# A change to a kernel

A Trainium2 kernel in raw Bass. Each change is traced through the code before it is run; then its result is given, and at the end why.

## The inputs

From the reference program:

~~~python
D_MODEL = 1024
BATCH = 1
SEQ = 1024
DEPTH = 2
GRID_W = 64
CTX_LEN = 256
ATT_HEADS = 8
ATT_KV_HEADS = 2
ATT_HEAD_DIM = 64
ATT_WIDTH = ATT_HEADS * ATT_HEAD_DIM
KV_WIDTH = ATT_KV_HEADS * ATT_HEAD_DIM
WINDOW = 128
BLOCK = 128
ROPE_BASE = 10000.0
M_HEADS = 4
M_HEAD_DIM = 128
M_WIDTH = M_HEADS * M_HEAD_DIM
CONV_K = 5
CHUNK = 128
N_DIR = 2
MIX_WIDTH = ATT_WIDTH + M_WIDTH
EPS = 1e-6
SPLIT_SIZES = (ATT_WIDTH, KV_WIDTH, KV_WIDTH, ATT_WIDTH, M_WIDTH, M_WIDTH, M_WIDTH, M_WIDTH, M_WIDTH, N_DIR * M_HEADS, N_DIR * M_HEADS)
IN_COLS = 2 * ATT_WIDTH + 2 * KV_WIDTH + 5 * M_WIDTH + 2 * N_DIR * M_HEADS
DEPTH_2 = 1
MIX_WIDTH_2 = D_MODEL
N_MIXERS = 4
GROUP_WIDTH = MIX_WIDTH_2 // N_MIXERS
ATT_HEADS_2 = 4
ATT_VDIM = GROUP_WIDTH // ATT_HEADS_2
ATT_QK = ATT_VDIM // 2
Q_BLOCK = 128
CONV_WIDTH = 31
CONV_GROUPS = 4
FNET_GROUPS = 4
SGU_CHUNK = 128
SGU_GROUPS = 4
D_FF = 4 * D_MODEL
A_COLS = 3 * GROUP_WIDTH
B_COLS = 2 * GROUP_WIDTH
C_COLS = GROUP_WIDTH
def setup_inputs(seed=0):
    out = dict(first_inputs(seed))
    for name, value in second_inputs(seed + 1).items():
        if name != "x":
            out[name + "_2"] = value
    return out
def setup_inputs(seed=0):
    import zlib
    import numpy as np
    out = dict(_drawn_inputs(seed))
    spreads = {}
    factors = {'norm_g': 4.315, 'conv_b': 24.695, 'sink': 8.0, 'head_g': 5.747}
    for name, (base, spread) in spreads.items():
        noise = np.random.default_rng([zlib.crc32(name.encode()), seed]).standard_normal(out[name].shape)
        drawn = base * np.exp(spread * noise) if base else spread * noise
        out[name] = __import__('jax').numpy.asarray(drawn.astype(out[name].dtype))
    for name, factor in factors.items():
        out[name] = (out[name] * factor).astype(out[name].dtype)
    return out
~~~

## The kernel

This version passes the check below. Parts that the changes do not touch are left out, as marked.

~~~python
from contextlib import ExitStack
import numpy as np
import concourse.bass as bass
from concourse import mybir
F32 = mybir.dt.float32
BF16 = mybir.dt.bfloat16
F16 = mybir.dt.float16
F32R = mybir.dt.float32r
ACT = mybir.ActivationFunctionType
ALU = mybir.AluOpType
AX_X = mybir.AxisListType.X
P = 128
D_MODEL = 1024
KT = D_MODEL // P
SEQ, CTX = 1024, 256
NX, NC = SEQ // P, CTX // P
NTOK = SEQ + CTX
NTILE = NX + NC
DEPTH = 2
HEADS, KV, DH = 8, 2, 64
MH, MD = 4, 128
MW = MH * MD
# ... lines 23 to 28 left out
TM_WIDTH = (MW, MW, 3 * MD, MD + P + 4 * MH)
# ... lines 30 to 40 left out
LN_KSCALE = float(-0.5 * np.log(MD))
# ... lines 42 to 121 left out
def host_layout(inputs):
# ... lines 123 to 153 left out
    for w in i["w_in"]:
        aq, ak, av, az, mq, mk, mv, mo, mz, mi, mf, _ = np.split(w, cut, 1)
        for kept, m in zip(w_tm, (mz, mo, mv[:, 0:3 * MD], np.concatenate([mv[:, 3 * MD:], av, mi, mf], 1))):
# ... lines 157 to 162 left out
    heads = i["w_out"][:, 0:HEADS * DH].reshape(DEPTH, KV, HEADS // KV, DH, D_MODEL).transpose(0, 2, 1, 3, 4)
    paired = np.concatenate([heads.reshape(DEPTH, HEADS * DH, D_MODEL), i["w_out"][:, HEADS * DH:]], 1)
    o["w_out"] = np.stack([rows(w) for w in paired])
# ... lines 166 to 170 left out
    o["w_out2"] = np.stack([rows(b) for b in np.split(two["w_out"], 2, 1)])
# ... lines 172 to 189 left out
def build(nc, A, out):
    with ExitStack() as ctx:
# ... lines 192 to 227 left out
        XH, XL, V_TM, TW, TS = 0, 10240, 20480, 22016, 38400
        QT, KR, CST, ROWS, TRIG, ROPE, ACC = 26112, 31232, 33920, 36504, 39064, 41112, 42904
# ... lines 230 to 289 left out
        c_state = part(XL + 5120, 2 * MH, MD + 1)
# ... lines 291 to 294 left out
        qk_ring = [[part(TW + 2048 * d + 1024 * u, 2 * MH, P) for u in range(2)] for d in range(2)]
        mv_ring = [[part(CST + 384 + 1032 * d + 516 * u, MH, MD + 1) for u in range(2)] for d in range(2)]
        w_out, w_out_lo = apart("w_out_raw", QT, KT, D_MODEL), rounded("w_out_lo", QT, KT, D_MODEL)
# ... lines 298 to 408 left out
        mv_dram = [dram(f"mv_{l}", [NTILE, P, MH, MD]) for l in range(DEPTH)]
        mqk_dram = [dram(f"mqk_{l}", [NTILE, P, 2 * MH, P]) for l in range(DEPTH)]
        inv_dram = [dram(f"inv_{l}", [NTILE, HEADS, P]) for l in range(DEPTH)]
        az_dram = [dram(f"az_{l}", [4, P, NTILE, P]) for l in range(DEPTH)]
        x_dram = [A["xall"]] + [dram(f"x_{l + 1}", [NTILE, P, D_MODEL]) for l in range(DEPTH)]
        def layer_tiles(l):
            return NTILE if l < DEPTH - 1 else NX
# ... lines 416 to 429 left out
        def first_block_layer(l, block, sems):
# ... lines 431 to 452 left out
            ada_after = ada_sems("after", 2) if l < DEPTH - 1 else None
# ... lines 454 to 461 left out
            m_ld = [[sem(f"m_ld{d}{u}") for u in range(2)] for d in range(2)]
# ... lines 463 to 465 left out
            ft_az_st = sem_per_slot("ft_az_st")
# ... lines 467 to 475 left out
            a_sink, a_sink_e, a_inv, a_spread, a_gated, a_out = [sem_per_layer(n) for n in (
                "a_sink", "a_sink_e", "a_inv", "a_spread", "a_gated", "a_out")]
            a_inv_out, a_inv_in = sem("a_inv_out"), sem("a_inv_in")
            by_dma = min(NX, layer_tiles(l) - 1)
            a_qh, a_kh, a_kl, a_k, a_t2 = [sem_per_layer(n) for n in ("a_qh", "a_kh", "a_kl", "a_k", "a_t2")]
            a_chain, a_fin = {l: Chain(sem("a_chain"))}, {l: Chain(sem("a_fin"))}
            m_s, m_k, m_m, m_w, m_y, m_d, m_kw, m_qs, m_p, m_num, m_del, m_c, m_h, m_init = [sem_per_layer(n) for n in (
                "m_s", "m_k", "m_m", "m_w", "m_y", "m_d", "m_kw", "m_qs", "m_p", "m_num", "m_del", "m_c", "m_h", "m_init")]
# ... lines 484 to 486 left out
            p_w, p_fg = sem_per_layer("p_w"), sem_per_layer("p_fg") if l == DEPTH - 1 else None
# ... lines 488 to 494 left out
            def query_blocks(body):
                nt = layer_tiles(l)
# ... lines 497 to 500 left out
            def tm_products():
                made = []
                for b in range(4):
                    for t in range(NTILE if b >= 2 else layer_tiles(l)):
# ... lines 505 to 511 left out
            def mlstm_steps(step, ctx_outputs):
                for j in range(NTILE):
                    tiles = (NX + j, NTILE - 1 - j) if j < NC else (j - NC, NX - 1 - (j - NC))
                    after = None if j == NTILE - 1 else NX + j + 1 if j < NC - 1 else j + 1 - NC
                    step(j, tiles, ctx_outputs or j >= NC, after, ctx_outputs or j >= NC - 1)
# ... lines 517 to 520 left out
            def _(sp):
                if l == 0:
                    for view, name in CONSTS:
                        sp.dma_start(view, A[name]).then_inc(const_ld, 16)
                def load_main(of, s, bufs, k):
# ... lines 526 to 528 left out
                    sp.dma_start(bufs[k % n], A["w_ada"][of, k][:, 0:2 * D_MODEL]).then_inc(s["ld"][k % n], 16)
                def load_gate(of, s, bufs, k):
                    sp.wait_ge(s["use"], KT + max(0, k - 1))
                    sp.dma_start(bufs[k % 2], A["w_ada"][of, k][:, 2 * D_MODEL:]).then_inc(s["ld"][k % 2], 16)
# ... lines 533 to 536 left out
                def load_first_tm(of, n):
                    at = slice(2 * n, 2 * n + 2)
                    sp.dma_start(tm_raw[0][:, at, :], A["w_tm0"][of][:, at, :]).then_inc(tm_w0[n], 16)
                def modulation():
                    if l == 0:
                        for t in range(3):
                            load_x(l, t)
                        sp.dma_start(ada_first[2], A["b_ada"][l]).then_inc(ada_own["b_ld"], 16)
# ... lines 545 to 551 left out
                def norm_tm(l):
# ... lines 553 to 556 left out
                    sp.dma_start(tm_raw[1], A["w_tm1"][l]).then_inc(tm_w[1], 16)
                    for t in range(6, NTILE):
                        load_x(l, t)
                    targets = (lambda t: (z_dram[l][t], MW), lambda t: (o_dram[l][t], MW),
                               lambda t: (mv_dram[l][t, :, 0:3, :].rearrange("p h d -> p (h d)"), 3 * MD),
                               lambda t: (mv_dram[l][t, :, 3, :], MD))
# ... lines 563 to 568 left out
                    for i, (b, t) in enumerate(made):
                        if t == 0 and b in (1, 2):
                            sp.wait_ge(tm_mm, i)
                            sp.dma_start(tm_raw[b + 1], A[f"w_tm{b + 1}"][l]).then_inc(tm_w[b + 1], 16)
                        if l == 0 and b == 1 and t < KT:
                            load_gate(l, ada_own, ada_first[1], t)
                        if t == 0 and b == 3:
                            sp.wait_ge(tm_mm, i)
                            for n in (1, 2):
                                sp.dma_start(ft_raw[n % 2], A["w_ft"][l, n - 1]).then_inc(ft_w[l][n % 2], 16)
                        if i >= 3:
                            store(i - 3, *made[i - 3])
                    for i in range(TM_ALL - 3, TM_ALL):
                        store(i, *made[i])
                def swap_halves(l, n):
                    sp.wait_ge(ft_ev[l], n + 1)
                    for at in range(0, P, 16):
                        to = at + 16 if at % 32 == 0 else at - 16
                        sp.dma_start(rope_b[n % 2][to:to + 16, :], cst[n % 2][at:at + 16, 0:SEQ]).then_inc(ft_swap[l][n % 2], 16)
                def ft(l):
                    sp.wait_ge(nt_tr, tile_no(l, NTILE))
                    sp.dma_start(cos_t, A["cos"]).then_inc(ft_trig[l], 16)
                    sp.dma_start(sin_t, A["sin"]).then_inc(ft_trig[l], 16)
                    sp.dma_start(wmask, A["wmask"].bitcast(BF16).rearrange("p b e k -> p b (e k)")).then_inc(a_mask[l], 16)
                    for n in range(3, F_TILES):
                        sp.wait_ge(ft_mm[l], n - 1)
                        sp.dma_start(ft_raw[n % 2], A["w_ft"][l, n - 1]).then_inc(ft_w[l][n % 2], 16)
                        if n - 2 < N_K + 5:
                            swap_halves(l, n - 2)
                def attention(l):
                    nt = layer_tiles(l)
                    for u in range(2):
                        sp.wait_ge(ft_az_st[l][u], 16 * 2)
                    def load_az(b, u):
                        sp.dma_start(az_st[u], az_dram[l][:, :, b, :].rearrange("j p n -> p j n")).then_inc(a_az[l][u], 16)
                    load_az(0, 0)
                    load_az(1, 1)
                    sp.wait_ge(g_cols[l], 4)
                    sp.dma_start(sel_raw[0:100, :, :], A["sel_hl"]).then_inc(m_sel_ld, 16)
                    for b in range(by_dma):
                        u = b % 2
                        sp.wait_ge(a_inv[l], b + 1)
                        if b > 0:
                            sp.wait_ge(a_inv_in, 32 * b)
                        sp.dma_start(inv_dram[l][b].rearrange("h p -> p h"), recip[:, u, :],
                                     allow_slow_non_contiguous=True).then_inc(a_inv_out, 16)
                        if b >= 2:
                            sp.wait_ge(a_out[l], b - 1)
                        sp.wait_ge(a_inv_out, 16 * b + 16)
                        for g in range(KV):
                            row = inv_dram[l][b, g:HEADS:KV].unsqueeze(0).to_broadcast([DH, 4, P])
                            sp.dma_start(inv_st[u][g * DH:(g + 1) * DH, :, :], row).then_inc(a_inv_in, 16)
# ... lines 621 to 642 stand in the diff
                    if l == DEPTH - 1:
                        sp.dma_start(final_g, A["final_g"]).then_inc(p_fg[l], 16)
                    sp.wait_ge(m_h[l], 2 * nt)
                    sp.wait_ge(m_del[l], 2 * NTILE)
                    sp.wait_ge(m_w[l], 2 * nt)
                    def load(t, u):
                        sp.dma_start(o_in[u], o_dram[l][t]).then_inc(p_o[l][u], 16)
                        sp.dma_start(z_in[u], z_dram[l][t]).then_inc(p_z[l][u], 16)
                    def load_in(t, u):
                        sp.dma_start(x_in[u], x_dram[l][t]).then_inc(p_x[l][u], 16)
                    def store(t, u):
                        sp.wait_ge(p_new[l], t + 1) if l == 0 else sp.wait_ge(f_x, t + 1)
                        sp.dma_start(x_dram[l + 1][t], x_new[l][u]).then_inc(p_store[u], 16)
                    def next_loads(t, u):
                        sp.wait_ge(p_hz[l], t + 1)
                        load(t + 2, u)
                    for t in range(2):
                        load(t, t)
                        load_in(t, t)
                    if l < DEPTH - 1:
                        sp.dma_start(ada_next[2], A["b_ada"][l + 1]).then_inc(ada_after["b_ld"], 16)
                        sp.wait_ge(p_first, 1)
                        for k in range(2):
                            load_main(l + 1, ada_after, ada_next[0], k)
                    next_loads(0, 0)
                    next_loads(1, 1)
                    for t in range(nt):
                        if t + 4 < nt:
                            next_loads(t + 2, t % 2)
                        if leads and t == nt - 1:
                            sp.wait_ge(p_mm[l], nt)
                            sp.wait_ge(nt_tr, tile_no(l + 1, 3))
                            for n in range(4):
                                load_first_tm(l + 1, n)
                        store(t, t % 2)
                        if t + 2 < nt:
                            load_in(t + 2, t % 2)
                        if l < DEPTH - 1 and 1 <= t < 4:
                            for k in (2 * t, 2 * t + 1):
                                load_main(l + 1, ada_after, ada_next[0], k)
                        if l < DEPTH - 1 and 4 <= t < 8:
                            for k in (2 * t - 8, 2 * t - 7):
                                load_gate(l + 1, ada_after, ada_next[1], k)
                        if leads and t == 6:
# ... lines 687 to 694 left out
                        if l == DEPTH - 1 and t == 2:
                            sp.wait_ge(p_first, 1)
                            sp.dma_start(uv_raw, A["w_uv2"]).then_inc(next_ld, 16)
                            sp.dma_start(g_row, A["norm1_g"]).then_inc(next_ld, 16)
# ... lines 699 to 709 left out
                mlstm(l)
                output(l)
            @block.tensor
            def _(pe):
# ... lines 714 to 786 left out
                def ft(l):
                    nt = layer_tiles(l)
# ... lines 789 to 829 left out
                def attention(l):
# ... lines 831 to 849 left out
                    def turn(s, h, n_win):
                        pe.wait_ge(a_e[l], s + 1)
                        n = 0
                        for bank, tiles, copied, done in zip((4, 5), turned(n_win), (a_t_dve, a_t_act), (a_t, a_t2)):
                            if not isinstance(s, int) or s > 0:
                                pe.wait_ge(copied[l], s)
                            for at in range(tiles):
                                mm = pe.transpose(ps[:, bank, at * P:(at + 1) * P], prob[h % 2][:, n * P:(n + 1) * P], ident[:, :])
                                n += 1
                            mm.then_inc(done[l], 1)
                    def values(b, j, n_win):
                        pe.wait_ge(a_t_act[l], HEADS * b + 2 * j + 2)
                        pe.wait_ge(a_t_dve[l], HEADS * b + 2 * j + 2)
                        n_all = (n_win + CTX) // P
                        for n in range(n_all):
                            tile = b + n if n < n_win // P else NX + 2 + n - n_win // P
                            for g in range(KV):
                                mm = pe.matmul(ps[DH * g:DH * (g + 1), 6, P * j:P * (j + 1)], v_tm[:, tile, g * DH:(g + 1) * DH],
                                               prob_t[j % 2][g][:, n, :], start=n == 0, stop=n == n_all - 1)
                        mm.then_inc(a_pv[l], 1)
                    def spread_inverse(b, u):
                        pe.wait_ge(a_inv[l], b + 1)
                        if b > by_dma:
                            pe.wait_ge(a_out[l], b)
                        for j in range(4):
                            for g in range(KV):
                                column = recip[:, u, 2 * j + g:2 * j + g + 1].to_broadcast([P, DH])
                                mm = pe.matmul(ps[DH * g:DH * (g + 1), 7, P * j:P * (j + 1)], column, ident[:, :], start=True, stop=True)
                        mm.then_inc(a_spread[l], 1)
                    def query_block(b, u, n_win, next_win):
                        s0 = b * HEADS
                        later = not isinstance(b, int) or b > 0
                        for h in range(HEADS):
                            turn(s0 + h, h, n_win)
                            if h + 2 < HEADS:
                                scores(s0 + h + 2, b, u, h + 2, n_win)
                            elif next_win is not None:
                                scores(s0 + h + 2, b + 1, 1 - u, h + 2 - HEADS, next_win)
                            if h == 1 and later:
                                values(b - 1, 3, 0 if isinstance(b, int) and b > NX else WIN)
                            if h == 2 and b > by_dma:
                                spread_inverse(b - 1, 1 - u)
                            if h == 3 and later:
                                pe.wait_ge(a_gated[l], b)
                            if h >= 3 and h % 2:
                                values(b, h // 2 - 1, n_win)
                    scores(0, 0, 0, 0, WIN)
                    pe.wait_ge(ft_ev[l], F_TILES)
                    scores(1, 0, 0, 1, WIN)
                    pe.wait_ge(g_cols[l], 4)
                    query_blocks(query_block)
                    last = layer_tiles(l) - 1
                    values(last, 3, WIN if last < NX else 0)
# ... lines 903 to 910 stand in the diff
                        st = qk_ring[d][n // 2 % 2]
                        pe.wait_ge(m_ld[d][n // 2 % 2], 32 * (n // 4) + 32)
                        if outputs:
                            c = n - 2 * (NTILE - nt)
                            first = isinstance(c, int) and c == 0
                            if not first:
                                pe.wait_ge(m_y[l], c)
                            for h in range(MH):
                                mm = pe.matmul(ps[:, 1, h * P:(h + 1) * P], sel_hl[0:100, d * MH + h, :], row_hl[0][0:100, bass.ts(tile, P)],
                                               start=True, stop=True)
                            mm.then_inc(m_m[l], 1)
                            if not first:
                                pe.wait_ge(m_qs[l], c)
                            for h in range(MH):
                                mm = pe.matmul(ps[:, 2, h * P:(h + 1) * P], sel_hl[0:100, d * MH + h, :], row_hl[1][0:100, bass.ts(tile, P)],
                                               start=True, stop=True)
                            mm.then_inc(m_w[l], 1)
                        if not isinstance(n, int) or n > 0:
                            pe.wait_ge(m_kw[l], n)
                        for h in range(MH):
                            mm = pe.transpose(ps[:, 3, h * P:(h + 1) * P], st[:, MH + h, :], ident[:, :])
                        mm.then_inc(m_k[l], 1)
                    def scores(n, d):
                        c = n - 2 * (NTILE - nt)
                        if not isinstance(c, int) or c > 0:
                            pe.wait_ge(m_p[l], c)
                        for h in range(MH):
                            st = qk_ring[d][n // 2 % 2]
                            mm = pe.matmul(ps[:, 0, h * P:(h + 1) * P], st[:, MH + h, :], st[:, h, :], start=True, stop=True)
# ... lines 940 to 945 stand in the diff
                            pe.wait_ge(m_qs[l], c + 1)
                            if not isinstance(c, int) or c > 0:
                                pe.wait_ge(m_h[l], c)
                            if not isinstance(n, int) or n >= 2:
                                pe.wait_ge(m_c[l], n - 1)
                            for h in range(MH):
                                o = ps[:, 4 + h // 2, (MD + 1) * (h % 2):(MD + 1) * (h % 2 + 1)]
                                pe.matmul(o, p_t[d][:, h, :], mv[:, h, :], start=True, stop=False)
                                mm = pe.matmul(o, q_w[d][:, h, :], c_state[:, d * MH + h, :], start=False, stop=True)
                            mm.then_inc(m_num[l], 1)
                        pe.wait_ge(m_kw[l], n + 1)
                        if not isinstance(n, int) or n > 0:
                            pe.wait_ge(m_c[l], n)
                        for h in range(MH):
                            mm = pe.matmul(ps[:, 6 + h // 2, (MD + 1) * (h % 2):(MD + 1) * (h % 2 + 1)],
                                           k_w[d][:, h, :], mv[:, h, :], start=True, stop=True)
                        mm.then_inc(m_del[l], 1)
                    def ahead(n, d, tile, outputs):
                        front(n, d, tile, outputs)
                        if outputs:
                            scores(n, d)
                    def step(j, tiles, outputs, next_tile, next_outputs):
                        ahead(2 * j + 1, 1, tiles[1], outputs)
                        back(2 * j, 0, tiles[0], outputs)
                        if next_tile is not None:
                            ahead(2 * j + 2, 0, next_tile, next_outputs)
                        back(2 * j + 1, 1, tiles[1], outputs)
                    ahead(0, 0, NX, nt > NX)
                    mlstm_steps(step, nt > NX)
                def output(l):
                    nt = layer_tiles(l)
                    def turn(t, u):
                        pe.wait_ge(p_hz[l], t + 1)
                        if t >= 2:
                            pe.wait_ge(p_lo[l], t - 1)
                        for j in range(MH):
                            mm = pe.transpose(ps[:, 4 + u, j * P:(j + 1) * P], h_z[u][:, j * P:(j + 1) * P], ident[:, :])
                        mm.then_inc(p_tr[l], 1)
                    def terms(to, k, c, hi, lo, start, stop):
                        w_hi, w_lo = [w[:, 512 * c:512 * (c + 1)] for w in (w_out_hi[k // 4][:, k % 4, :], w_out_lo[:, k, :])]
                        pe.matmul(to, hi, w_hi, start=start, stop=False)
                        pe.matmul(to, hi, w_lo, start=False, stop=False)
                        return pe.matmul(to, lo, w_hi, start=False, stop=stop)
                    def first_half(t, u):
# ... lines 990 to 1061 left out
                mlstm(l)
                output(l)
            @block.vector
            def _(dve):
# ... lines 1066 to 1118 left out
                def norm_tm(l):
# ... lines 1120 to 1130 left out
                    def evacuate(i, b, t):
# ... lines 1132 to 1137 left out
                        else:
                            dve.tensor_copy(tm_st[i % 4][:, 0:MD], got[:, 0:MD])
                            dve.tensor_copy(v_tm[:, t + 1 if t < NX else t + 2, :], got[:, MD:MD + P])
                            ins = dve.tensor_copy(gates_tm[:, t, :, 0:MH], got[:, MD + P:MD + P + 4 * MH].rearrange("p (n h) -> p n h", n=4))
# ... lines 1142 to 1274 left out
                def conv(l, c):
# ... lines 1276 to 1281 left out
                    n = ACC_LEN if c >= MH or layer_tiles(l) > NX else SEQ
# ... lines 1283 to 1291 left out
                def ft(l):
                    nt = layer_tiles(l)
# ... lines 1294 to 1317 left out
                    for u in range(2):
                        dve.wait_ge(ft_az_st[l][u], 32 - 16 * u)
# ... lines 1320 to 1336 left out
                            gate_columns(l, 2)
                def attention(l):
                    ch, fin = a_chain[l], a_fin[l]
                    def head_max(s, u, h, n_win):
                        dve.wait_ge(a_s[l], s + 1)
                        r = h % 2
                        at = ps_flat[:, 1024 * r + P:1024 * r + P + NKEY] if n_win else ps[:, 2 * r + 1, 0:CTX]
                        ch.start(s)
                        ch(dve, dve.tensor_reduce(row_max[:, u, h:h + 1], at, AX_X, ALU.max, negate=True))
                        dve.tensor_scalar(neg_max[:, u, h:h + 1], row_max[:, u, h:h + 1], DH ** -0.5, neg_sink[:, l, h:h + 1],
                                          ALU.mult, ALU.min).then_inc(a_nm[l], 1)
                    def invert(b, u):
                        fin.start(b)
                        dve.wait_ge(a_sink_e[l], b + 1)
                        if b >= 2:
                            dve.wait_ge(a_inv_out, 16 * min(b - 1, by_dma))
                        fin(dve, dve.tensor_tensor(lsum[:, u, :], lsum[:, u, :], sink_e[:, u, :], ALU.add))
                        dve.reciprocal(recip[:, u, :], lsum[:, u, :]).then_inc(a_inv[l], 1)
                    def gate_out(b, u):
                        dve.wait_ge(a_pv[l], 4 * b + 4)
                        dve.wait_ge(a_az[l][u], (8 * (b - u) if not isinstance(b, int) else 16 * (b // 2)) + 16)
                        dve.tensor_tensor(att_t[:, :, b, :], ps[:, 6, :].rearrange("p (j n) -> p j n", j=4), az_st[u], ALU.mult)\
                            .then_inc(a_gated[l], 1)
                    def divide(b):
                        dve.wait_ge(a_spread[l], b - by_dma + 1)
                        dve.wait_ge(a_gated[l], b + 1)
                        dve.wait_ge(a_out[l], b)
                        dve.tensor_tensor(att_t[:, :, b, :], att_t[:, :, b, :], ps[:, 7, :].rearrange("p (j n) -> p j n", j=4), ALU.mult)\
                            .then_inc(a_out[l], 1)
                    def query_block(b, u, n_win, next_win):
                        s0 = HEADS * b
                        later = not isinstance(b, int) or b > 0
                        for h in range(HEADS):
                            dve.wait_ge(a_t[l], s0 + h + 1)
                            n = turned(n_win)[0]
                            dve.tensor_copy(prob_t[h // 2 % 2][h % 2][:, 0:n, :], ps[:, 4, 0:n * P].rearrange("p (n q) -> p n q", n=n))\
                                .then_inc(a_t_dve[l], 1)
                            if h == 2 and later:
                                gate_out(b - 1, 1 - u)
                            if h + 2 < HEADS:
                                head_max(s0 + h + 2, u, h + 2, n_win)
                            elif next_win is not None:
                                head_max(s0 + h + 2, 1 - u, h + 2 - HEADS, next_win)
                            if h == HEADS - 2:
                                dve.wait_ge(a_nm[l], s0 + HEADS)
                                dve.tensor_tensor(sink_e[:, u, :], neg_max[:, u, :], sink[:, l, :], ALU.add).then_inc(a_sink[l], 1)
                            if h == 0 and later:
                                invert(b - 1, 1 - u)
                            if h == 4 and b > by_dma:
                                divide(b - 1)
                            if isinstance(b, int) and b == NX - 1 and h in (4, 5):
                                low_rows(h - 4)
                    def low_rows(n):
                        dve.wait_ge(m_high, n + 1)
# ... lines 1391 to 1410 stand in the diff
                        if not isinstance(c, int) or c >= 2:
                            dve.wait_ge(m_d[l], c - 1)
                        a_col = cols[:, 0].rearrange("p t r -> p (t r)")
                        for h in range(MH):
                            ins = dve.scalar_tensor_tensor(out=dec_y[d][:, h, :], in0=ps[:, 1, h * P:(h + 1) * P],
                                                           scalar=a_col[:, bass.ds(tile * 36 + 32 * d + h, 1)], in1=tri[:, d, :],
                                                           op0=ALU.subtract, op1=ALU.max)
                        ins.then_inc(m_y[l], 1)
                        dve.wait_ge(m_w[l], c + 1)
                        if not isinstance(c, int) or c >= 2:
                            dve.wait_ge(m_num[l], c - 1)
                        st = qk_ring[d][n // 2 % 2]
                        dve.tensor_tensor(q_w[d], ps[:, 2, :].rearrange("p (h t) -> p h t", h=MH), st[:, 0:MH, :], ALU.mult)\
                            .then_inc(m_qs[l], 1)
                    def weigh(n, d):
                        c = n - 2 * (NTILE - nt)
                        dve.wait_ge(m_s[l], c + 1)
                        dve.wait_ge(m_d[l], c + 1)
                        dve.tensor_tensor(p_t[d], ps[:, 0, :].rearrange("p (h t) -> p h t", h=MH), dec_y[d], ALU.mult)\
                            .then_inc(m_p[l], 1)
                    def denominators(n, d, tile):
                        c = n - 2 * (NTILE - nt)
                        ch.start(3 * c)
                        dve.wait_ge(m_num[l], c + 1)
                        num = ps[:, 4:6, 0:2 * (MD + 1)].rearrange("p b (h v) -> p b h v", h=2)
                        ch(dve, dve.tensor_copy(den[:, d, 0, :].rearrange("p (b h) -> p b h", b=2), num[:, :, :, MD]))
                        ch(dve, dve.scalar_tensor_tensor(out=den[:, d, 1, :], in0=den[:, d, 0, :], scalar=-1.0, in1=den[:, d, 0, :],
                                                         op0=ALU.mult, op1=ALU.max))
                        ch(dve, dve.tensor_tensor(den[:, d, 2, :], den[:, d, 1, :], cols[:, 2, tile, 32 * d:32 * d + MH], ALU.max))
                        dve.reciprocal(den[:, d, 3, :], den[:, d, 2, :]).then_inc(m_inv[l], 1)
                    def after(n, d, tile, outputs):
                        if outputs:
                            denominators(n, d, tile)
                        dve.wait_ge(m_del[l], n + 1)
                        dec = decay_b[:, :, :].rearrange("p n j -> p (n j)")
                        for h in range(MH):
                            c_h = c_state[:, d * MH + h, :]
                            ins = dve.scalar_tensor_tensor(out=c_h, in0=c_h, scalar=dec[:, bass.ds((d * MH + h) * NTILE + tile, 1)],
                                                           in1=ps[:, 6 + h // 2, (MD + 1) * (h % 2):(MD + 1) * (h % 2 + 1)],
                                                           op0=ALU.mult, op1=ALU.add)
                        ins.then_inc(m_c[l], 1)
                    def ahead(n, d, tile, outputs):
                        if outputs:
                            before(n, d, tile)
                            weigh(n, d)
                    def step(j, tiles, outputs, next_tile, next_outputs):
                        ahead(2 * j + 1, 1, tiles[1], outputs)
                        after(2 * j, 0, tiles[0], outputs)
                        if next_tile is not None:
                            ahead(2 * j + 2, 0, next_tile, next_outputs)
                        after(2 * j + 1, 1, tiles[1], outputs)
                    ahead(0, 0, NX, nt > NX)
                    mlstm_steps(step, nt > NX)
                def output(l):
                    nt = layer_tiles(l)
                    def heads_norm(t, u):
# ... lines 1467 to 1471 left out
                        dve.tensor_scalar(stat[:, 1, 0:MH], stat[:, 0, 0:MH], 1.0 / MD, EPS, ALU.mult, ALU.add).then_inc(p_ms[l], 1)
# ... lines 1473 to 1475 left out
                        dve.tensor_tensor(h_n.rearrange("p (h v) -> p h v", h=MH), h_g[u].rearrange("p (h v) -> p h v", h=MH),
                                          bcast(stat[:, 2, 0:MH], MD), ALU.mult).then_inc(p_hn[l], 1)
# ... lines 1478 to 1555 left out
                mlstm(l)
                output(l)
            @block.scalar
            def _(act):
# ... lines 1560 to 1588 left out
                def norm_tm(l):
# ... lines 1590 to 1592 left out
                    def evacuate(i, b):
# ... lines 1594 to 1598 left out
                        else:
                            ins = act.activation(tm_st[i % 4][:, 0:3 * MD], ps[:, 4 + i % 4, 0:3 * MD], ACT.Copy)
                        ins.then_inc(tm_ev_act, 1)
                    nt = layer_tiles(l)
# ... lines 1603 to 1655 left out
                def ft(l):
                    nt = layer_tiles(l)
# ... lines 1658 to 1680 left out
                    def attention_gate(j, n, u):
# ... lines 1682 to 1684 left out
                        elif j == 2:
                            act.wait_ge(ft_az_st[l][u], 16)
# ... lines 1687 to 1692 left out
                        act.dma_start(az_dram[l][j, :, 0:nt, :], cst[u][:, 0:nt * P].rearrange("p (t n) -> p t n", n=P))\
                            .then_inc(ft_az_st[l][u], 16)
# ... lines 1695 to 1711 left out
                    def silu(c, u, ntok):
# ... lines 1713 to 1721 left out
                        act.dma_start(mqk_dram[l][0:ntok // P, :, c, :].rearrange("t p n -> p t n"),
# ... lines 1723 to 1756 left out
                def mlstm(l):
                    nt = layer_tiles(l)
                    def weigh_keys(n, d, tile):
                        act.wait_ge(m_k[l], n + 1)
                        if not isinstance(n, int) or n >= 2:
                            act.wait_ge(m_del[l], n - 1)
# ... lines 1763 to 1771 left out
                    def divide(n, d, tile):
# ... lines 1773 to 1779 left out
                        for h in range(MH):
                            num = ps[:, 4 + h // 2, (MD + 1) * (h % 2):(MD + 1) * (h % 2) + MD]
                            ins = act.activation(to[:, h * MD:(h + 1) * MD], num, ACT.Copy, scale=den[:, d, 3, h:h + 1])
                        ins.then_inc(m_h[l], 1)
                    def high_out(k):
                        act.wait_ge(p_w[l], 16)
                        act.activation(w_out_hi[k // 4][:, k % 4, :], w_out[:, k, :], ACT.Copy).then_inc(w_high, 1)
                    def ahead(n, d, tile, outputs):
                        if outputs:
                            decays(n, d)
                        weigh_keys(n, d, tile)
                    def step(j, tiles, outputs, next_tile, next_outputs):
                        ahead(2 * j + 1, 1, tiles[1], outputs)
                        if outputs:
                            divide(2 * j, 0, tiles[0])
                        if next_tile is not None:
                            ahead(2 * j + 2, 0, next_tile, next_outputs)
                        if outputs:
                            divide(2 * j + 1, 1, tiles[1])
                        for k in HIGH_AT.get(j, ()):
                            high_out(k)
                    act.wait_ge(m_init[l], 1)
                    ahead(0, 0, NX, nt > NX)
                    mlstm_steps(step, nt > NX)
                def output(l):
                    nt = layer_tiles(l)
                    def gate(t, u):
# ... lines 1807 to 1811 left out
                        for h in range(MH):
                            ins = act.activation(sq_junk[:, h * P:(h + 1) * P], h_g[u][:, h * MD:(h + 1) * MD], ACT.Square,
# ... lines 1814 to 1848 left out
                    act.wait_ge(m_del[l], 2 * NTILE)
# ... lines 1850 to 1895 left out
                mlstm(l)
                output(l)
            @block.gpsimd
            def _(pool):
                def inverse_root(dst, src, n):
                    return pool.tensor_tensor(dst, src, minus_half[:, 0:n], ALU.pow)
                def row_roots(of, tiles):
                    for t in tiles:
# ... lines 1904 to 1920 left out
                def attention(l):
# ... lines 1922 to 1936 left out
                    def divide(b):
                        pool.wait_ge(a_q[l], 2 * min(b + 3, layer_tiles(l)))
                        pool.wait_ge(a_gated[l], b + 1)
                        pool.wait_ge(a_inv_in, 32 * b + 32)
                        pool.tensor_tensor(att_t[:, :, b, :], att_t[:, :, b, :], inv_st[b % 2], ALU.mult).then_inc(a_out[l], 1)
                        pool.wait_ge(a_out[l], b + 1)
                    for b in range(2, layer_tiles(l)):
# ... lines 1944 to 1960 left out
                    for b in range(layer_tiles(l) - 2, by_dma):
# ... lines 1962 to 1966 left out
                def mlstm(l):
                    nt = layer_tiles(l)
                    pool.wait_ge(a_out[l], nt)
                    pool.wait_ge(m_rows, 2)
                    for t in range(2):
                        attended(t, att_hi[t], att_lo[t])
                    def low_out(k):
                        pool.wait_ge(w_high, k + 1)
                        pool.tensor_tensor(w_out_lo[:, k, :], w_out[:, k, :], w_out_hi[k // 4][:, k % 4, :].bitcast(F32), ALU.subtract).then_inc(w_low, 1)
                    def join(n, d, tile):
                        pool.wait_ge(m_h[l], n - 2 * (NTILE - nt) + 1)
                        pool.tensor_tensor(h_acc[:, tile, :], h_acc[:, tile, :], h_tmp[d], ALU.add).then_inc(m_sum, 1)
                    def step(j, tiles, outputs, next_tile, next_outputs):
                        if outputs and second_visit(j):
                            for d in range(2):
                                join(2 * j + d, d, tiles[d])
                        for k in HIGH_AT.get(j, ()):
                            low_out(k)
                    mlstm_steps(step, nt > NX)
                def output(l):
                    nt = layer_tiles(l)
                    pool.wait_ge(m_del[l], 2 * NTILE)
# ... lines 1989 to 2021 left out
                mlstm(l)
                output(l)
        def second_block(number, block, sems):
# ... lines 2025 to 2088 left out
            def _(sp):
                def load_x(t):
                    sp.dma_start(x_res[:, t, :], x_dram[DEPTH][t]).then_inc(x_ld[t], 16)
                def load_ft(n):
# ... lines 2093 to 2096 left out
                    sp.dma_start(f2_raw[n % 2], A["w_ft2"][n]).then_inc(f2_ld[n % 2], 16)
# ... lines 2098 to 2104 left out
                for view, name in CONST2:
                    sp.dma_start(view, A[name]).then_inc(const2, 16)
                sp.wait_ge(uv_mm, NX)
                sp.dma_start(v_raw, A["w_v2"]).then_inc(v_ld, 16)
                sp.dma_start(k_base[TERMS:ROWS2, :], A["alibi_k"]).then_inc(kb_ld, 16)
# ... lines 2110 to 2112 left out
                sp.dma_start(rep_raw, A["rep"]).then_inc(rep_ld, 16)
# ... lines 2114 to 2116 left out
                sp.dma_start(dft_s, A["dft_s"]).then_inc(tab_ld, 16)
                for m in range(2):
                    sp.wait_ge(d_s[m], 4 * NX)
                sp.dma_start(wo_raw[0], A["w_out2"][0]).then_inc(wo_ld[0], 16)
                sp.wait_ge(d_t, 8 * NX)
                sp.dma_start(wo_raw[1], A["w_out2"][1]).then_inc(wo_ld[1], 16)
                for t in range(NX):
                    load_x(t)
                def load_up(g, u):
                    sp.dma_start(w_up[u], A["w_up"][g]).then_inc(up_ld[u], 16)
                def load_down(g):
                    sp.dma_start(w_down, A["w_down"][g]).then_inc(dn_ld, 16)
# ... lines 2129 to 2135 left out
                sp.dma_start(g2_row, A["norm2_g"]).then_inc(g2_ld, 16)
# ... lines 2137 to 2147 left out
                sp.dma_start(w_last, A["w_down"][GROUPS - 1]).then_inc(last_ld, 16)
                sp.wait_ge(dn_mm, 16 * (GROUPS - 1))
                sp.dma_start(final_g2, A["final_g2"]).then_inc(fg_ld, 16)
# ... lines 2151 to 2157 left out
            def _(pe):
# ... lines 2159 to 2248 left out
                def attention():
# ... lines 2250 to 2282 left out
                    def query_block(b, u):
                        last, first = b == NX - 1, b == 0
# ... lines 2285 to 2475 left out
            def _(dve):
# ... lines 2477 to 2624 left out
                def mixers():
# ... lines 2626 to 2665 left out
                    def spectrum(j):
# ... lines 2667 to 2671 left out
                        for src, add, first in ((even[:, 1:QUAR], odd[j][:, 0:QUAR - 1], 2), (uneven, odd[j][:, QUAR - 1:HALF - 1], 1)):
                            dve.scalar_tensor_tensor(out=y[:, first:HALF:2], in0=src, scalar=b, in1=add, op0=ALU.add, op1=ALU.add)
                            ins = dve.scalar_tensor_tensor(out=y[:, SEQ - first:HALF:-2], in0=src, scalar=b, in1=add, op0=ALU.add, op1=ALU.subtract)
# ... lines 2675 to 2717 left out
                def mlp():
# ... lines 2719 to 2730 left out
                    def adds(g, first=0, last=16):
                        for j in range(first, last):
# ... lines 2733 to 2768 left out
            def _(act):
# ... lines 2770 to 3018 left out
                for view, name in FIRST2:
                    act.dma_start(view, A[name]).then_inc(first2, 16)
# ... lines 3021 to 3076 left out
~~~

## The check

Each version is built for the chip and then run in the instruction-level simulator with its race detector on. The run must end, and the outputs must be finite and agree with the reference within bounds. A version can fail by a data race, a semaphore race, a deadlock, NaN or inf, wrong values, a read of memory that it has not written, or a refusal by the build. The simulator fills memory that was never written with NaN and refuses most reads of bytes that still belong to an earlier tile.

## Change 1, to the kernel above

~~~diff
--- before.py
+++ after.py
@@ -621,22 +621,31 @@
                         if b + 2 < nt:
                             sp.wait_ge(a_gated[l], b + 1)
                             load_az(b + 2, u)
-                def mlstm(l):
-                    nt = layer_tiles(l)
+                        if b == 2:
+                            mlstm_first(l)
+                def load_state(j, tiles, outputs):
+                    for d in range(2):
+                        if j >= 2:
+                            sp.wait_ge(m_del[l], 2 * (j - 2) + d + 1)
+                        first = 0 if outputs else MH
+                        sp.dma_start(qk_ring[d][j % 2][:, first:, :], mqk_dram[l][tiles[d], :, first:, :]).then_inc(m_ld[d][j % 2], 16)
+                        sp.dma_start(mv_ring[d][j % 2][:, :, 0:MD], mv_dram[l][tiles[d]]).then_inc(m_ld[d][j % 2], 16)
+                def mlstm_first(l):
                     for u in range(4):
                         sp.wait_ge(tm_out[u], 16 * ((TM_ALL - u + 3) // 4))
                     for u in range(2):
                         sp.wait_ge(mqk_out[u], 16 * 4)
                     def step(j, tiles, outputs, next_tile, next_outputs):
-                        for d in range(2):
-                            if j >= 2:
-                                sp.wait_ge(m_del[l], 2 * (j - 2) + d + 1)
-                            first = 0 if outputs else MH
-                            sp.dma_start(qk_ring[d][j % 2][:, first:, :], mqk_dram[l][tiles[d], :, first:, :]).then_inc(m_ld[d][j % 2], 16)
-                            sp.dma_start(mv_ring[d][j % 2][:, :, 0:MD], mv_dram[l][tiles[d]]).then_inc(m_ld[d][j % 2], 16)
-                        if j == 1:
-                            sp.wait_ge(a_out[l], nt)
-                            sp.dma_start(w_out, A["w_out"][l]).then_inc(p_w[l], 16)
+                        if j < 2:
+                            load_state(j, tiles, outputs)
+                    mlstm_steps(step, layer_tiles(l) > NX)
+                def mlstm(l):
+                    nt = layer_tiles(l)
+                    sp.wait_ge(a_out[l], nt)
+                    sp.dma_start(w_out, A["w_out"][l]).then_inc(p_w[l], 16)
+                    def step(j, tiles, outputs, next_tile, next_outputs):
+                        if j >= 2:
+                            load_state(j, tiles, outputs)
                     mlstm_steps(step, nt > NX)
                 def output(l):
                     nt = layer_tiles(l)
@@ -903,8 +912,6 @@
                     spread_inverse(last, last % 2)
                 def mlstm(l):
                     nt = layer_tiles(l)
-                    pe.wait_ge(a_out[l], nt)
-                    pe.wait_ge(m_init[l], 1)
                     pe.wait_ge(m_high, 3)
                     pe.wait_ge(m_rows, 2)
                     def front(n, d, tile, outputs):
@@ -940,6 +947,9 @@
                         mm.then_inc(m_s[l], 1)
                     def back(n, d, tile, outputs):
                         mv = mv_ring[d][n // 2 % 2]
+                        if n == 0:
+                            pe.wait_ge(m_init[l], 1)
+                            pe.wait_ge(a_out[l], nt)
                         if outputs:
                             c = n - 2 * (NTILE - nt)
                             pe.wait_ge(m_p[l], c + 1)
@@ -1391,20 +1401,18 @@
                         dve.tensor_tensor(row_hl[n][64:100, :], (row_m, row_i)[n], row_hl[n][0:36, :].bitcast(F32), ALU.subtract).then_inc(m_rows, 1)
                     head_max(0, 0, 0, WIN)
                     head_max(1, 0, 1, WIN)
+                    for d in range(2):
+                        for u in range(2):
+                            dve.memset(mv_ring[d][u][:, :, MD:MD + 1], 1.0)
                     query_blocks(query_block)
                     last = layer_tiles(l) - 1
                     invert(last, last % 2)
                     gate_out(last, last % 2)
+                    dve.memset(c_state, 0.0).then_inc(m_init[l], 1)
                     divide(last)
                 def mlstm(l):
                     nt = layer_tiles(l)
                     ch = m_chain[l]
-                    dve.wait_ge(a_out[l], nt)
-                    dve.wait_ge(a_spread[l], nt - by_dma)
-                    for d in range(2):
-                        for u in range(2):
-                            dve.memset(mv_ring[d][u][:, :, MD:MD + 1], 1.0)
-                    dve.memset(c_state, 0.0).then_inc(m_init[l], 1)
                     def before(n, d, tile):
                         c = n - 2 * (NTILE - nt)
                         dve.wait_ge(m_m[l], c + 1)
~~~

### Trace

1. The diff in order.
 - SP `attention`: at `b == 2` it calls the new `mlstm_first(l)`. `load_state` holds the old loads of `qk_ring` and `mv_ring` on `m_ld`. `mlstm_first` takes the `tm_out` and `mqk_out` waits and the loads for j = 0, 1. `mlstm` waits `a_out` at `nt`, loads `w_out`, then does j >= 2.
 - PE `mlstm`: the waits on `a_out` and `m_init` leave the head.
 - PE `back`: both waits return at `n == 0`.
 - DVE `attention`: the ones go into `mv_ring[..., MD]` after `head_max(1)`. The zeroing of `c_state` with `m_init` goes between `gate_out(last)` and `divide(last)`.
 - DVE `mlstm`: the waits on `a_out` and `a_spread` and the memsets are removed.

2. SP order and counts. `by_dma` is min(8, 9) = 8 for layer 0 and min(8, 7) = 7 for layer 1, so b = 2 occurs in both. The `tm_out` waits concern stores that SP issued itself, and `mqk_out` concerns ACT stores from `ft`; neither needs later attention work, so no cycle arises. `mlstm_steps` runs j = 0..9, and the step loads only j = 0 and 1. For layer 1 `outputs` is False there, so `first` = 4, as the removed block had it. Each load pair adds 32 to `m_ld[d][u]`; PE wants `32 * (n // 4) + 32`: n = 0 wants 32, n = 4 (j = 2, u = 0) wants 64, and n = 19 (j = 9, u = 1) wants 160, five pairs. The counts agree.

3. Can SP block? `load_state(2)` waits `m_del` 1, which needs PE `back(0)`, which needs `a_out` = nt and `m_init`. SP has passed `a_out` = nt before j = 2, and `m_init` rises on DVE without needing SP again. The last `load_state(9)` on d = 1 waits `m_del` 16, before step 9 consumes it. No cycle.

4. Space under `w_out`: `QT` = 26112 plus 8 * 1024 words = 34304, which is `CST + 384`, exactly where `mv_ring` starts. `qk_ring` spans 22016 to 26112 and stops at `QT`. So early loads and the later `w_out` load do not overlap. Nor do loads and ones collide: the load takes `[:, :, 0:MD]`, the memset column MD.

5. PE's earlier front. In layer 0 `front(0)` writes banks 1, 2, 3 and `scores` bank 0 before `a_out`; in layer 1, where `outputs` is False, `front(0)` writes bank 3 only. Could attention still read those banks? `turn` waited `a_e` for every head, and the exponentials follow the maxima through `a_nm`, so banks 0 to 3 have been read. Banks 4 to 7 are written only in `back`, where at n = 0 `a_out` = nt covers `divide(last)`, the reader of bank 7. `sel_hl` and `row_hl` stay covered by `m_high` 3 and `m_rows` 2. This closes.

6. DVE's removed waits. `divide(last)` itself waits `a_spread`, `a_gated` and `a_out` = last before DVE enters `mlstm`, so Pool's divisions precede `before`. The `c_state` memset, however, precedes `divide(last)`. In layer 1 Pool's last divisions can still run then, reading `inv_st` and `att_t`. Whether words 15360 to 16392 overlap these cannot be told, since their addresses are left out. No finding rests on that.

7. The ones memset, now at the start of attention. `mv_ring[d][u]` starts at `CST + 384 + 1032 * d + 516 * u`. The relative columns for d = 1, u = 0 are 1416 + 128 = 1544, 1673, 1802, 1931; for u = 1 they are 2060, 2189, 2318, 2447. The region from `CST` 33920 to `ROWS` 36504 is 2584 words, matching two `cst` slots of up to 1292 words. The declaration of `cst` is left out; the name, the constant and the use `cst[n % 2][..., 0:SEQ]` place slot 1 near relative 1280 to 1292. The ones of d = 1 would therefore fall into `cst[1]`.

8. Who still reads `cst[1]`? ACT's `attention_gate` issues `act.dma_start(az_dram[l][j, :, 0:nt, :], cst[u][:, 0:nt * P]...)` with `.then_inc(ft_az_st[l][u], 16)`. There are four j over two slots, and SP confirms two stores per slot: `sp.wait_ge(ft_az_st[l][u], 16 * 2)`. DVE's printed wait is `dve.wait_ge(ft_az_st[l][u], 32 - 16 * u)`: 32 for slot 0 but only 16 for slot 1. So DVE has seen three stores complete, and slot 1's second store is not among them. That fits gates 0, 1 and 2 before the convolutions and gate 3 after them. The slot assignment and the waits in 1320 to 1336 are left out, so the position of gate 3 is an inference.

9. Does another path order that store before the memset? DVE waits `a_s` 1 and 2 in the two `head_max` calls. PE issues the second scores after `pe.wait_ge(ft_ev[l], F_TILES)`, which by its name and use counts evacuations; the store increments `ft_az_st`, not `ft_ev`. An evacuation finished on ACT does not mean the following DMA has read its source; the Trainium skill's DMA page gives a transfer roughly 2 µs of fixed time and takes only the full semaphore count as completion. SP holds the full wait of 32, yet before the memset DVE waits on nothing that SP raises after that wait. In the earlier version the memset stood behind `a_out` = nt. That implied `a_gated`, then the `a_az` loads issued by SP after both 32 waits, so the store was done. Moving the memset drops this chain.

10. Extent of the overlap: for nt = 10 the store reads 1280 words of slot 1, for nt = 8 it reads 1024, relative about 1292 to 2316. Columns 1544 to 2189 lie inside in both layers. A DVE write and a DMA read of the same SBUF words then have no order. If the write won, ones would enter the stored gate.

11. The early `mv_ring` loads over the same slots are different: SP passed both 32 waits and `a_inv` 3 first, so the convolutions and stores are over. The counts, PE's banks and the deadlock question all close. The weak point is the hoisted ones memset against gate 3's store from `cst[1]`, an unordered pair that the race detector would report at the start of attention in layer 0. The left-out lines could still hold a wait, so the forecast is a probable data race rather than a certain one.

Verdict before the run: it fails with a data race (chance of passing: 27 in 100).

### Result

The version failed with a data race.

~~~text
RaceCondition: Single-core race (core 0)
WRITE(arena_sb) without proper synchronization with prior op READ(arena_sb) that updates ft_az_st1_0 to 32, but this WRITE only waited on ft_az_st1_0 >= 16. The prior op is SDMA packets on HWDGE queue of Activation (qActDynamicHW) engines 0,1,2,3,4,5,6,7,8,9,10,11,12,13,14,15 (#11 on engine 0).
Prior Instruction I-8131 : ACT DMACopy wait:S[ft_ev_0]>=18 out=[dt.float32@az_0_dram_set+491520:[[1280, 128], [1, 1280]]] in=[dt.float32@arena_sb_set+35212:[[51880, 128], [1, 1280]]] queue=qActDynamicHW mode=Copy oob_is_err=True cce_op=AluOpType.bypass single_packet=False ant_dge_precooked=True  update:S[ft_az_st1_0]+=16
Current Instruction I-6505 : DVE Memset out=[dt.float32@arena_sb_set+34948:[[51880, 128], [129, 4]]] mode=Const constant=1065353216 
~~~

## Trying a fix

Steps 8 and 9 found this: DVE knows `ft_az_st1_0` only to 16, while the ACT store I-8131, reading 35212 to 36491, raises it to 32. I-6505 writes from 34948 by 129 (d = 0, u = 1), reaching 35335. DVE must wait for slot 1's 32 before the ones.

~~~diff
--- before.py
+++ after.py
@@ -1402,4 +1402,5 @@
                     head_max(0, 0, 0, WIN)
                     head_max(1, 0, 1, WIN)
+                    dve.wait_ge(ft_az_st[l][1], 32)
                     for d in range(2):
                         for u in range(2):
~~~

SP already waits for the same 32, and the store needs only `ft_ev`, so the new wait adds no cycle. Slot 0 was already awaited to 32. What may have been hidden is the early `m_init`: in layer 1 the zeroing of `c_state`, and ACT work behind `m_init`, can run beside Pool's last divisions, at addresses left out. The early `qk_ring` loads carry a similar risk. A pass is somewhat more likely than not. Chance of passing: 66 in 100.

The patched version passed the check.

The run confirms that waiting for slot 1's full count before the ones removes the race, and that no other fault follows in the checker; the patched version was not run on a chip. It cures the fault. It gives up the overlap of the store with the work that DVE starts in `query_blocks`. The ones could instead stand beside the `c_state` memset, after `gate_out(last)`, whose `a_az` wait already implies the finished stores; that version was not run.

## Why change 1 failed

The message shows a write that is not ordered after a DMA's read of the same words: it must follow the DMA's full count, by its own engine's wait or through a chain of waits on other engines. The Trainium skill's DMA page agrees that only the full increment shows completion, so on a chip the store could carry ones into the gate (not run).

Before change 1 the memset stood behind `dve.wait_ge(a_out[l], nt)`, which implied the `a_az` loads that SP issues after its own full waits on both slots.

The trace in hindsight. Step 8 decided it, reading 16 for slot 1; step 9 ruled out the other paths and named the lost chain. Step 7 gave columns for d = 1 alone, while the pair reported is d = 0, u = 1, whose fourth column is relative 1415, past slot 1's start at 1292. The d = 1 columns at 1544 to 2447 also lie in the 1280-word read, likely further pairs of the same race.

The placement of `cst[1]` and of gate 3 rested on left-out lines. The message settles slot 1's start at 35212 and, by offset 491520 = 3 * 128 * 10 * 128, that gate 3 (j = 3) is the slot's second store; it does not show where gate 3 stands among the convolutions. The zeroing of `c_state` before `divide(last)`, doubted in step 6, stays in the patched version, so the checker accepts it; a chip was not run.

To carry over. When a write is hoisted over a buffer that reuses a DMA source, compute its words against that source and check that the engine's own waits, or a chain of waits through other engines, still cover the full semaphore count of the last DMA that reads those words, not only an earlier one's.
